# A change to a kernel

A Trainium2 kernel in raw Bass. Each change is traced through the code before it is run; then its result is given, and at the end why.

## The inputs

From the reference program:

~~~python
D_MODEL = 1024
BATCH = 1
SEQ = 512
DEPTH = 2
DEC_BATCH = 8
DEC_SEQ = 1
PAST_LEN = 1024
PAGE_SIZE = 128
DN_HEADS = 4
DN_DK = 128
DN_DV = 128
DN_CONV = 4
DN_CHUNK = 64
DA_HEADS = 4
DA_DH = 64
DA_DV = 2 * DA_DH
FFN_DIM = ((8 * D_MODEL // 3 + 127) // 128) * 128
PLE_DIM = 256
Q_BLOCK = 128
RMS_EPS = 1e-6
DN_QK = DN_HEADS * DN_DK
DN_V = DN_HEADS * DN_DV
DN_CONV_CH = 2 * DN_QK + DN_V
DA_QK = DA_HEADS * 2 * DA_DH
DA_V = DA_HEADS * DA_DV
IN_WIDTHS = (DN_CONV_CH, DN_V, DN_HEADS, DN_HEADS, DA_QK, DA_QK, DA_V, D_MODEL, D_MODEL)
D_IN = DN_CONV_CH + DN_V + 2 * DN_HEADS + 2 * DA_QK + DA_V + 2 * D_MODEL
kernel_name = "hybrid_deltanet_diffattn_macaron_step"
~~~

The reference program's inputs, by name, type and shape:

~~~text
x_prompt: float32 [1, 512, 1024]
x_sample: float32 [8, 1, 1024]
cache_k: float32 [2, 80, 128, 4, 128]
cache_v: float32 [2, 80, 128, 4, 128]
state_delta: float32 [2, 8, 4, 128, 128]
state_conv: float32 [2, 8, 3, 1536]
page_table: int32 [8, 8]
p_prompt: float32 [2, 1, 512, 256]
p_sample: float32 [2, 8, 1, 256]
norm_ffn1: float32 [2, 1024]
ffn1_w1: float32 [2, 1024, 2816]
ffn1_w3: float32 [2, 1024, 2816]
ffn1_w2: float32 [2, 2816, 1024]
norm_mix: float32 [2, 1024]
w_in: float32 [2, 1024, 5640]
dn_conv_w: float32 [2, 4, 1536]
dn_a_log: float32 [2, 4]
dn_dt_bias: float32 [2, 4]
dn_norm: float32 [2, 128]
da_lambda_q1: float32 [2, 64]
da_lambda_k1: float32 [2, 64]
da_lambda_q2: float32 [2, 64]
da_lambda_k2: float32 [2, 64]
da_norm: float32 [2, 128]
w_a: float32 [2, 512, 1024]
w_b: float32 [2, 512, 1024]
w_o: float32 [2, 1024, 1024]
norm_ffn2: float32 [2, 1024]
ffn2_w1: float32 [2, 1024, 2816]
ffn2_w3: float32 [2, 1024, 2816]
ffn2_w2: float32 [2, 2816, 1024]
norm_ple: float32 [2, 1024]
w_ple_gate: float32 [2, 1024, 1024]
w_ple: float32 [2, 256, 1024]
norm_final: float32 [1024]
~~~

## The kernel

This version passes the check below. Parts that the changes do not touch are left out, as marked.

~~~python
import math
from contextlib import ExitStack
import numpy as np
import concourse.bass as bass
from concourse import mybir
ALU = mybir.AluOpType
ACT = mybir.ActivationFunctionType
AXX = mybir.AxisListType.X
F32 = mybir.dt.float32
R32 = mybir.dt.float32r
I32 = mybir.dt.int32
P = 128
# ... lines 13 to 15 left out
NSEQ = 8
T = SEQ + NSEQ
HT = T // 2
DEPTH = 2
H = 4
# ... lines 21 to 52 left out
M_SEL = M_MAP + 2
M_HM = M_SEL + NSEQ * H
M_SM = M_HM + H
NCM = M_SM + 4
# ... lines 57 to 69 left out
def mixer_constants():
# ... lines 71 to 81 left out
    for l in range(LV):
        c[:, M_ML + CH * l:M_ML + CH * (l + 1)] = (x >> (l + 1) == r >> (l + 1)) & (x >> l & 1 == 1) & (r >> l & 1 == 0)
    c[:, M_I64:M_I64 + CH] = r == x
    d = np.arange(SEQ)[None, :] - (SEQ - P)
    c[:, M_DIST:M_DIST + SEQ] = np.where(d <= i, d - i, NEG)
    for h in range(H):
        slope = 2.0 ** (-8.0 * (h + 1) / H) / SCALE
        for m in range(2):
            for q in range(NSEQ):
                row = 32 * h + NSEQ * m + q
                c[row, M_BIAS:M_BIAS + PAST] = -slope * (PAST - np.arange(PAST))
                c[row, M_CMAT + q * H + h] = 1.0
                c[row, M_OWN + q] = 1.0
                c[row, M_MAP + m] = 1.0
    for g in range(4):
        for q in range(NSEQ):
            for h in range(H):
# ... lines 99 to 106 stand in the diff
        self.sem, self.steps, self.iters, self.bias, self.count = sem, steps, iters, bias, 0
    def at(self, step, layer, i=0):
        n = len(self.steps)
        return layer * (self.iters * n) + i * n + (self.bias + self.steps.index(step) + 1)
    def on(self, step, layer):
        self.count = self.count + 1
        assert self.at(step, layer) == self.bias + self.count, (step, layer, self.count)
        return self.sem
    def begin(self, layer, i=0):
        n = len(self.steps)
        return layer * (self.iters * n) + i * n + self.bias
def hybrid_trunk(nc, A, O):
    ctx = ExitStack()
    with ctx:
        base = [(nc.sbuf_base + 31) // 32 * 32]
        def at(name, shape, dt, offset):
            return nc.alloc_sbuf_tensor_at(name, shape, dt, offset=offset)
# ... lines 124 to 128 left out
            def sb(self, name, shape, dt=F32):
                t = at(name, shape, dt, self.at)
                self.at += size(shape)
                return t
        top = Region(base[0])
        sb = top.sb
        X = sb("X", [P, KD, T])
        h_at = top.at
        Hh = sb("Hh", [P, KD, T], R32)
        Hl = sb("Hl", [P, KD, T], R32)
# ... lines 139 to 142 left out
        whi = sb("whi", [P, 2, 2048], R32)
        wlo_at = top.at
        wlo = sb("wlo", [P, 2, 2048], R32)
# ... lines 146 to 155 left out
        PTl = at("PTl", [P, 2, T], R32, top.at - size([P, 2, T]))
# ... lines 157 to 160 left out
        PTh = at("PTh", [P, 2, T], R32, top.at - size([P, 2, T]))
        g_at = top.at
        Gh = sb("Gh", [P, KF, T], R32)
        Gl = sb("Gl", [P, KF, T], R32)
        assert top.at <= nc.sbuf_usable_end, (top.at, nc.sbuf_usable_end)
        end = nc.sbuf_usable_end
        mix = Region(g_at)
        U = mix.sb("U", [P, NU, T])
        cm_at = mix.at
        CM = mix.sb("CM", [P, NCM])
# ... lines 171 to 184 left out
        dv, qk, bk = (mix.sb(n, [P, NSEQ, H]) for n in ("dv", "qk", "bk"))
        ucol, ocol = mix.sb("ucol", [P, 4, H]), mix.sb("ocol", [P, 4, H])
# ... lines 187 to 189 left out
        Cm, Co = mix.sb("Cm", [P, NSEQ * H]), mix.sb("Co", [P, NSEQ * H])
        po, aq = mix.sb("po", [P, NSEQ, H]), mix.sb("aq", [P, H, NSEQ])
        mx, nm, sm, rc = (mix.sb(n, [P, 2, 2]) for n in ("mx", "nm", "sm", "rc"))
        rawtail = mix.sb("rawtail", [P, NCONV, 11])
        scr_at = mix.at
        s0 = Region(scr_at)
        wba = s0.sb("wba", [P, KD, 32])
        wbg = s0.sb("wbg", [P, KD, 32])
        BA = s0.sb("BA", [P, T])
        assert s0.at <= scr_at + 16384, s0.at - scr_at
        s1 = Region(scr_at + 16384)
        scin = s1.sb("scin", [P, NCONV, 24])
        csam = s1.sb("csam", [P, NCONV, NSEQ])
        ctmp = s1.sb("ctmp", [P, NCONV, NSEQ])
        G2 = [P, 2, SEQ]
        d = Region(scr_at)
# ... lines 206 to 211 stand in the diff
        x0 = Region(raw_at)
        st1 = x0.sb("st1", [P, 4, SEQ])
        Tm, W = x0.sb("Tm", G2), x0.sb("W", G2)
        sc = at("sc", [P, 2, 2, SEQ], F32, raw_at + 8192)
        hr = Region(h_at)
        Ke, Kd, Vt = (hr.sb(n, [P, 4, SEQ]) for n in ("Ke", "Kd", "Vt"))
        st0 = at("st0", [P, 4, SEQ], F32, hr.at)
        S, Sd, vn = hr.sb("S", [P, 2, H, P]), hr.sb("Sd", [P, H, P]), hr.sb("vn", [P, 2, 2 * P])
        srow = hr.sb("srow", [P, P])
        assert hr.at <= raw_at
        aT = at("aT", [P, 4, SEQ], F32, pt_at)
        assert tmp_at + size([P, 2, T]) >= pt_at + 8192
        st = (st0, st1)
        Lx, Lb = (at(n, [P, SEQ], F32, tmp_at + 2048 * m) for m, n in enumerate(("Lx", "Lb")))
        Zx, Eb = (at(n, [P, SEQ], F32, tb_at + 2048 * m) for m, n in enumerate(("Zx", "Eb")))
        Es = at("Es", [P, PAST], F32, tmp_at)
        Osb = at("Osb", [P, SEQ], F32, scr_at + 13312)
        bias = [at(f"bias{n}", [P, SEQ], F32, o) for n, o in enumerate((h_at + 2 * T * 4, scr_at + 13312))]
# ... lines 230 to 237 stand in the diff
        Mh = at("Mh", [P, KD, T], R32, g_at + 8 * T * 4)
        sg = at("sg", [P, 2, KD, T], F32, cm_at)
        Ml = at("Ml", [P, KD, T], R32, cm_at)
        assert cm_at + 2 * KD * T * 4 <= end
        z = Region(g_at)
        lrow = z.sb("lrow", [P, 8 * HD])
        lpr = z.sb("lpr", [P, 4 * HD])
        lsum = z.sb("lsum", [P, 4])
        pg = at("pg", [P, 2, 2, T], F32, g_at)
        pu = at("pu", [P, KD, T], F32, g_at + 4 * T * 4)
        yr = Region(g_at)
        yT = yr.sb("yT", [P, KD, T])
        ps = ctx.enter_context(nc.psum_tensor("ps", [P, 8, 512], F32))
        ident = CC[:, C_ID:C_ID + P]
        ones = CC[:, C_ONE:C_ONE + P]
        eps = CC[:, C_EPS:C_EPS + 1]
# ... lines 254 to 286 left out
        def track(name, steps, iters=1, bias=0):
            return Track(sem(name), steps.split(), iters, bias)
# ... lines 289 to 305 left out
        t_pe = track("t_pe", "ba tok gcum sab")
        t_dve = track("t_dve", "csam ba bt ax g kdx sexp sab")
        t_act = track("t_act", "csam w beta softplus decays asam")
        l_act = track("l_act", "sq0 sq1 rt0 rt1", 4)
        l_pe = track("l_pe", "sum0 sum1", 4)
        l_dve = track("l_dve", "n0 n1", 4)
        def per(steps, *of):
            return " ".join(f"{n}{g}" for g in of for n in steps.split())
        lv = " ".join(f"w{l}0 w{l}1 t{l}0 u{l}0 t{l}1 u{l}1" for l in levels[:-1])
        d_pe = track("d_pe", "e0 qk0 x00 x01 kt0 vt0 kt1 vt1 e1 qk1 x10 kt2 vt2 x11 kt3 vt3 u00 t00 u01 t01 "
                     + lv + " w50 w51 u50 u51 kc0 kc1 vn0 ds0 " + " ".join(f"vn{n} c{n - 1}" + (f" o{n // 2 - 1}" if n % 2 == 0 else "") + f" ds{n}" for n in range(1, 8)) + " c7 o3")
        d_dve = track("d_dve", "z0 lb0 at0 nt0 qd00 z1 qd01 ke0 kd0 ke1 kd1 lb1 at1 nt1 qd10 qd11 ke2 kd2 ke3 kd3 t00 t01 "
                      + " ".join(f"t{l}0 t{l}1" for l in levels[:-1]) + " kc0 kc1 " + " ".join(f"vn{n} s{n} sd{n}" for n in range(7)) + " vn7 s7")
        d_act = track("d_act", "l0 x00 x01 vt0 vt1 l1 x10 x11 vt2 vt3 u00 u01 "
                      + " ".join(f"w{l}0 w{l}1 u{l}0 u{l}1" for l in levels) + " " + " ".join(f"c{2 * p} c{2 * p + 1} o{p}" for p in range(4)))
        d_pool = track("d_pool", " ".join(f"m{l}0 m{l}1" for l in range(LV)))
        s_pe = track("s_pe", " ".join(f"q{b} r{b} t{b} o{b}0 o{b}1 o{b}2 o{b}3" for b in range(2)))
        s_dve = track("s_dve", "cols " + " ".join(f"z{b} q{b} u{b} x{b} m{b} o{b}0 o{b}1 o{b}2 o{b}3" for b in range(2)))
        s_pool = track("s_pool", "a0 a1")
        q_pe = track("q_pe", "k0 k1 own " + " ".join(f"k{j}" for j in range(2, 16)) + " p " + " ".join(f"v{j}" for j in range(16)) + " so")
        q_dve = track("q_dve", "qz own k0 max c pz o")
        q_act = track("q_act", "exp os")
        q_pool = track("q_pool", "qz pz")
        NI = 4 * H
        def item(i):
# ... lines 331 to 338 stand in the diff
        n_act = track("n_act", " ".join(f"rt{k - 1} sq{k} yh{k - 1}" if k else "sq0" for k in range(8)) + " rt7 yh7")
        n_pe = track("n_pe", " ".join(f"sum{k}" for k in range(8)))
        n_dve = track("n_dve", " ".join(f"y{k} yl{k}" for k in range(8)))
        g_act = track("g_act", " ".join(f"s{n}" for n in range(8)) + " h0 h1 h2 h3")
        g_dve = track("g_dve", "m0 l0 m1 l1 m2 l2 m3 l3")
        p_act = track("p_act", "hi")
        p_dve = track("p_dve", "lo")
        e_act = track("e_act", "s", 4)
        e_dve = track("e_dve", "x", 4)
        block = ctx.enter_context(nc.Block())
        def page_index(sp_, n):
            return sp_.value_load(pages[0:1, n:n + 1], min_val=0, max_val=A["cache_v"].shape[1] - 1)
        def cache_pages(sp_, cache, L, t, known):
            s, half = (t % NSEQ, t // NSEQ) if t < 16 else ((t - 16) // 2, t % 2)
            for g in range(4):
                n = s * NPAGE + half * 4 + g
                pg = known[n] if n in known else page_index(sp_, n)
# ... lines 356 to 360 left out
        def _(sp_):
# ... lines 362 to 381 left out
            def state_store(L, b):
                sp_.wait_ge(s_dve.sem, s_dve.at(f"o{b}3", L))
# ... lines 384 to 396 left out
            for L in range(DEPTH):
# ... lines 398 to 400 left out
                sp_.dma_start(CM[:, :], A["const_mix"]).then_inc(cm_load, 16)
# ... lines 402 to 439 left out
                sp_.wait_ge(d_dve.sem, d_dve.at("s7", L))
# ... lines 441 to 443 left out
                sp_.wait_ge(a_pe.sem, a_pe.at("at33", L))
                load(L, B_GATE + 1, 1, A["w_gate"][L, 1])
                sp_.wait_ge(a_pe.sem, a_pe.at("out3", L))
# ... lines 447 to 470 left out
        def eq(x):
            return x.unsqueeze(2).broadcast_to([x.shape[0], x.shape[1], P])
        def heads(x):
            return x.unsqueeze(1).broadcast_to([P, H, P])
# ... lines 475 to 484 left out
        def col4(x):
            return x.unsqueeze(2).broadcast_to([x.shape[0], x.shape[1], P])
        def grid(x):
            return x.rearrange("p (x a c) -> p a x c", x=4, a=2)
        def rows(o):
            return CM[:, o:o + CH].unsqueeze(1).broadcast_to([P, 2 * H, CH])
        def flat(x):
            return x.rearrange("p (a c) -> p a c", c=CH)
        def inner(x):
            return x.rearrange("p t h -> p (t h)").unsqueeze(2).broadcast_to([P, 2 * H, CH])
# ... lines 495 to 497 left out
        def _(pe):
# ... lines 499 to 585 left out
            def tr(out, in_, rows=P):
                return nc.tensor.transpose(out, in_, CC[0:rows, C_ID:C_ID + rows])
# ... lines 588 to 590 left out
            for L in range(DEPTH):
# ... lines 592 to 621 left out
                nc.tensor.matmul(ps[0:NSEQ, 6, 64:72], BA[:, SEQ:T], CC[:, C_FOLD:C_FOLD + 2 * H], start=True, stop=True
                                 ).then_inc(t_pe.on("tok", L), 1)
# ... lines 624 to 631 left out
                nc.tensor.matmul(ps[:, 7, 0:16], CM[:, M_UP:M_UP + P], gv, start=True, stop=True)
                nc.tensor.matmul(ps[:, 7, 16:32], CM[:, M_BD:M_BD + P], gv, start=True, stop=True)
                for b in range(2):
                    last = nc.tensor.matmul(ps[:, 7, 32 + 16 * b:48 + 16 * b], CM[:, M_HALF + P * b:M_HALF + P * (b + 1)], gv,
# ... lines 636 to 644 left out
                def decay(G):
                    pe.wait_ge(d_dve.sem, d_dve.at(f"z{G}", L))
# ... lines 647 to 650 left out
                    nc.tensor.matmul(ps[:, 4, :], CM[:, M_GT:M_GT + P], Zx[:, :], start=True, stop=True).then_inc(d_pe.on(f"e{G}", L), 1)
                def grams(G):
                    if G:
                        pe.wait_ge(d_dve.sem, d_dve.at("nt0", L))
# ... lines 655 to 663 left out
                def expand(G, b):
# ... lines 665 to 669 left out
                    nc.tensor.matmul(ps[:, 7, :], CM[:, M_HALF + P * b:M_HALF + P * (b + 1)], Zx[:, :], start=True, stop=True
                                     ).then_inc(d_pe.on(f"x{G}{b}", L), 1)
                def tokens(p):
# ... lines 673 to 675 left out
                    else:
                        pe.wait_ge(d_dve.sem, d_dve.at(f"kd{p - 2}", L))
                        pe.wait_ge(d_act.sem, d_act.at(f"vt{p - 2}", L))
                    for v in range(2):
# ... lines 680 to 683 left out
                        last.then_inc(d_pe.on(f"vt{p}" if v else f"kt{p}", L), 1)
# ... lines 685 to 691 left out
                def invert_first(G):
                    pe.wait_ge(d_pool.sem, d_pool.at(f"m0{G}", L))
                    if G:
                        pe.wait_ge(d_dve.sem, d_dve.at("kd3", L))
                        pe.wait_ge(d_act.sem, d_act.at("vt2", L))
                    else:
                        pe.wait_ge(d_act.sem, d_act.at("x11", L))
                        pe.wait_ge(d_dve.sem, d_dve.at("nt1", L))
# ... lines 700 to 702 left out
                    cells(TB[G], n0, lambda r, c: CM[r, M_I64:M_I64 + CH], None, False).then_inc(d_pe.on(f"t0{G}", L), 1)
                def invert_low(l, G):
                    pe.wait_ge(d_pool.sem, d_pool.at(f"m{l}{G}", L))
                    pe.wait_ge(d_dve.sem, d_dve.at(f"t{l - 1}{G}", L))
# ... lines 707 to 723 left out
                def state_read(b):
                    pe.wait_ge(st_load[b], L * 16 + 16)
                    pe.wait_ge(s_dve.sem, s_dve.at(f"z{b}", L))
                    if b:
                        pe.wait_ge(s_dve.sem, s_dve.at("o03", L))
                    else:
                        pe.wait_ge(d_act.sem, d_act.at("vt3", L))
                    for s in range(4):
                        for h in range(H):
                            o = P * s + 32 * h
                            last = nc.tensor.matmul(ps[32 * h:32 * h + 32, 3, 384:512], dqz[:, o:o + 32], st[b][:, s, h * P:(h + 1) * P],
                                                    start=s == 0, stop=s == 3)
                    last.then_inc(s_pe.on(f"q{b}", L), 1)
                def state_back(b):
                    pe.wait_ge(s_dve.sem, s_dve.at(f"q{b}", L))
                    last = tr(ps[:, 3, 384:512], srow[:, :])
                    if b == 0:
                        last = nc.tensor.matmul(ps[:, 3, 32:64], ones, qk[:, :, :].rearrange("p s h -> p (s h)"), start=True, stop=True)
# ... lines 742 to 749 stand in the diff
                                     ).then_inc(s_pe.on(f"o{b}{s}", L), 1)
                def own_score():
                    pe.wait_ge(q_dve.sem, q_dve.at("qz", L))
                    pe.wait_ge(d_act.sem, d_act.at("vt3", L))
                    for h in range(H):
                        last = nc.tensor.matmul(ps[32 * h:32 * h + 32, 3, 320:320 + NSEQ], qa[:, h, :], U[:, U_K + h, SEQ:T], start=True, stop=True)
                    last.then_inc(q_pe.on("own", L), 1)
                def key(t):
                    s, half = t % NSEQ, t // NSEQ
                    cache_ready(pe, L, t)
                    if s == 0 and half:
                        pe.wait_ge(q_dve.sem, q_dve.at("k0", L))
                    elif s == 0:
                        pe.wait_ge(q_dve.sem, q_dve.at("qz", L))
                        pe.wait_ge(d_dve.sem, d_dve.at("nt1", L))
                    for h in range(H):
# ... lines 766 to 769 left out
                def probs():
                    pe.wait_ge(q_dve.sem, q_dve.at("c", L))
                    pe.wait_ge(d_dve.sem, d_dve.at("kc0", L))
# ... lines 773 to 775 left out
                def value(j):
                    s, half = j // 2, j % 2
                    cache_ready(pe, L, 16 + j)
                    if j == 0:
                        pe.wait_ge(q_dve.sem, q_dve.at("pz", L))
                        pe.wait_ge(s_dve.sem, s_dve.at("o13", L))
# ... lines 782 to 785 left out
                def sample_out():
                    pe.wait_ge(q_act.sem, q_act.at("os", L))
                    for h in range(H):
                        last = nc.tensor.matmul(ps[:, 3, h * NSEQ:(h + 1) * NSEQ], Osb[:, h * P:(h + 1) * P],
                                                CM[:, M_SEL + h * NSEQ:M_SEL + (h + 1) * NSEQ], start=True, stop=True)
                    last.then_inc(q_pe.on("so", L), 1)
                def att_tok(h):
# ... lines 793 to 796 left out
                    for t in range(4):
                        last = tr(ps[:, 6, t * P:(t + 1) * P], U[:, U_V + h, t * P:(t + 1) * P])
                    last.then_inc(a_pe.on(f"vt{h}", L), 1)
                def att_scores(h, q):
                    n = (q + 1) * P
                    if h or q:
                        pe.wait_ge(a_dve.sem, a_dve.at(f"max{h}{q - 1}" if q else f"max{h - 1}3", L))
                    else:
                        pe.wait_ge(d_dve.sem, d_dve.at("kc0", L))
                    for m in range(2):
                        r = slice(HD * m, HD * (m + 1))
                        last = nc.tensor.matmul(ps[:, 4 + m, 0:n], U[r, U_Q + h, q * P:(q + 1) * P], U[r, U_K + h, 0:n],
                                                start=True, stop=True)
                    last.then_inc(a_pe.on(f"score{h}{q}", L), 1)
                def att_tr(h, q):
                    pe.wait_ge(a_dve.sem, a_dve.at(f"attn{h}{q}", L))
                    pe.wait_ge(a_act.sem, a_act.at(f"at{h}{q - 1}" if q else f"vt{h}", L))
                    for t in range(q + 1):
                        last = tr(ps[:, 6, t * P:(t + 1) * P], sc[:, q % 2, 0, t * P:(t + 1) * P])
                    last.then_inc(a_pe.on(f"at{h}{q}", L), 1)
                def att_out(h):
# ... lines 818 to 822 left out
                    last.then_inc(a_pe.on(f"out{h}", L), 1)
                def scan_new(n):
                    G, x = n // 4, n % 4
                    if n:
                        pe.wait_ge(d_dve.sem, d_dve.at(f"s{n - 1}", L))
                    else:
                        pe.wait_ge(d_dve.sem, d_dve.at("kc1", L))
                        pe.wait_ge(d_act.sem, d_act.at("u51", L))
                    for a in range(2):
                        for h in (2 * a, 2 * a + 1):
                            b = part(h % 2)
                            last = nc.tensor.matmul(ps[b, 0, wide(0, h)], Ui[b, G, cell(x, h)], Vt[b, n // 2, wide(n % 2, h)],
                                                    start=True, stop=n == 0)
                        if n:
                            for h in (2 * a, 2 * a + 1):
                                last = nc.tensor.matmul(ps[part(h % 2), 0, wide(0, h)], U[:, 4 + h, CH * n:CH * (n + 1)],
                                                        S[:, n % 2, turn(h), :], start=False, stop=True)
                    last.then_inc(d_pe.on(f"vn{n}", L), 1)
                def scan_state(n):
                    pe.wait_ge(d_dve.sem, d_dve.at(f"vn{n}", L))
                    if n:
                        pe.wait_ge(d_act.sem, d_act.at(f"c{n - 1}", L))
                    for h in range(H):
                        b = part(h % 2)
                        last = nc.tensor.matmul(ps[:, 1 + h % 2, wide(0, h)], Kd[b, n // 2, wide(n % 2, h)], vn[b, n % 2, wide(0, h)],
                                                start=True, stop=True)
                    last.then_inc(d_pe.on(f"ds{n}", L), 1)
                def scan_out(n):
                    G, x, y = n // 4, n % 4, n % 2
                    def out(h):
                        return ps[part(h % 2), 1 + y, 256 + h // 2 * P:256 + (h // 2 + 1) * P]
                    for a in range(2):
                        if n:
                            for h in (2 * a, 2 * a + 1):
                                nc.tensor.matmul(out(h), U[:, h, CH * n:CH * (n + 1)], S[:, n % 2, turn(h), :], start=True, stop=False)
                        for h in (2 * a, 2 * a + 1):
                            b = part(h % 2)
                            last = nc.tensor.matmul(out(h), attnT[b, G, cell(x, h)], vn[b, n % 2, wide(0, h)], start=n == 0, stop=True)
                    last.then_inc(d_pe.on(f"c{n}", L), 1)
                def scan_turn(p):
                    pe.wait_ge(d_act.sem, d_act.at(f"c{2 * p + 1}", L))
                    if p:
                        pe.wait_ge(a_act.sem, a_act.at(f"out{p - 1}", L))
                    else:
                        pe.wait_ge(q_dve.sem, q_dve.at("pz", L))
                    for t in range(4):
                        last = tr(ps[:, 7, t * P:(t + 1) * P], Vt[:, 0, t * P:(t + 1) * P])
                    last.then_inc(d_pe.on(f"o{p}", L), 1)
                decay(0)
# ... lines 872 to 912 left out
                    if l == 1:
                        state_outer(0, 1)
                    elif l == 2:
                        state_outer(0, 3)
                    elif l == 3:
                        state_back(1)
                    elif l == 4:
                        state_outer(1, 0)
                    else:
                        state_outer(1, 2)
                    if l < LV - 1:
                        key(3 * l + 3)
                    invert(l, 1)
                kcd(0)
                kcd(1)
                att_tok(0)
# ... lines 929 to 934 stand in the diff
                        att_tr(*divmod(i - 2, 4))
                    if i > 1 and i % 4 == 1:
                        scan_turn(i // 4 - 1)
                    if i < NI:
                        if i % 2:
                            scan_state(i // 2)
                        else:
                            scan_new(i // 2)
                    if i > 1 and i % 2 == 0 and i <= NI:
                        scan_out(i // 2 - 1)
# ... lines 945 to 951 stand in the diff
                sample_out()
                pe.wait_ge(d_dve.sem, d_dve.at("s7", L))
                pe.wait_ge(d_act.sem, d_act.at("o3", L))
                def head_sum(k):
                    pe.wait_ge(n_act.sem, n_act.at(f"sq{k}", L))
                    if k > 1:
                        pe.wait_ge(n_act.sem, n_act.at(f"rt{k - 2}", L))
                    else:
                        pe.wait_ge(a_act.sem, a_act.at("out3", L))
                    for c in range(2):
                        last = nc.tensor.matmul(ps[:, 4 + 2 * (k % 2) + c, 0:HT], ones, tb[:, k % 2, c * HT:(c + 1) * HT],
                                                start=True, stop=True)
                    last.then_inc(n_pe.on(f"sum{k}", L), 1)
                def gate_mid(j):
                    head_sum(j)
                    if j == 0:
# ... lines 968 to 1026 left out
        def split_chunk_dve(dve, L, nj, m, par):
# ... lines 1028 to 1031 left out
            nc.vector.scalar_tensor_tensor(out=col(Hl, m), in0=Xc(m), scalar=gain(L, nj, m), in1=col(Hh, m).bitcast(F32),
                                           op0=ALU.mult, op1=ALU.subtract).then_inc(h_ready, 1)
# ... lines 1034 to 1042 left out
        def _(act):
# ... lines 1044 to 1099 left out
            for L in range(DEPTH):
# ... lines 1101 to 1156 left out
                def decay(G):
                    act.wait_ge(d_pe.sem, d_pe.at(f"e{G}", L))
                    if G:
                        act.wait_ge(d_dve.sem, d_dve.at("nt0", L))
# ... lines 1161 to 1163 left out
                def expand(G, b):
                    act.wait_ge(d_pe.sem, d_pe.at(f"x{G}{b}", L))
                    if G or b:
                        act.wait_ge(d_dve.sem, d_dve.at("qd00" if b and not G else f"qd{G}0" if b else "qd01", L))
                    A_(Eb[:, :], ps[:, 7, :], ACT.Exp).then_inc(d_act.on(f"x{G}{b}", L), 1)
                def values(p):
                    act.wait_ge(d_pe.sem, d_pe.at(f"vt{p}", L))
                    A_(Vt[:, p, :], ps[:, 1 + 2 * (p % 2), :], ACT.Copy).then_inc(d_act.on(f"vt{p}", L), 1)
# ... lines 1172 to 1180 left out
                def att_tok(h):
                    act.wait_ge(a_pe.sem, a_pe.at(f"vt{h}", L))
                    if h > 1:
                        act.wait_ge(a_pe.sem, a_pe.at(f"out{h - 2}", L))
                    A_(vtok[:, h % 2, :], ps[:, 6, :], ACT.Copy).then_inc(a_act.on(f"vt{h}", L), 1)
# ... lines 1186 to 1192 left out
                def att_tr(h, q):
                    act.wait_ge(a_pe.sem, a_pe.at(f"at{h}{q}", L))
                    A_(aT[:, 0:q + 1, q * P:(q + 1) * P], ps[:, 6, 0:(q + 1) * P].rearrange("p (t c) -> p t c", c=P), ACT.Copy
                       ).then_inc(a_act.on(f"at{h}{q}", L), 1)
                def att_out(h):
                    act.wait_ge(a_pe.sem, a_pe.at(f"out{h}", L))
# ... lines 1199 to 1232 left out
                for i in range(NI + 2):
                    if i >= 6 and i % 4 == 2:
                        att_out((i - 6) // 4)
                    if i > 1:
                        att_tr(*divmod(i - 2, 4))
# ... lines 1238 to 1241 left out
                    if i < NI:
                        if i > 1 and i % 4 == 1:
                            att_tok(i // 4)
                        att_exp(*divmod(i, 4))
                        if i in (9, 11, 13):
                            normal((i - 9) // 2)
                    elif i == NI:
# ... lines 1249 to 1259 left out
                act.wait_ge(s_dve.sem, s_dve.at("o13", L))
# ... lines 1261 to 1347 left out
        def _(pool):
            for s_, v in ((split_done, FREE), (block_done, FREE), (evac, FREE), (h_ready, FREE), (gl_done, FREE), (cv_done, 2)):
                pool.sem_inc(s_, v)
            def lo(L, n, p, cols=2048):
                pool.wait_ge(hi_done, L * NB + n + 1)
                nc.gpsimd.tensor_tensor(wlo[:, p, 0:cols], raw[:, p, 0:cols], whi[:, p, 0:cols].bitcast(F32), ALU.subtract
# ... lines 1354 to 1358 left out
            def ffn(L, nb, hid):
                with pool.Fori(0, KF // 2) as i:
                    for p in range(2):
                        pool.wait_ge(gh_done, L * 2 * KF + 2 * i + (hid * KF + p + 1))
                        nc.gpsimd.tensor_tensor(col(Gl, 2 * i + p), tb[:, p, :], col(Gh, 2 * i + p).bitcast(F32), ALU.subtract
                                                ).then_inc(gl_done, 1)
            for L in range(DEPTH):
# ... lines 1366 to 1370 left out
                def mask(l, G):
# ... lines 1372 to 1374 left out
                    else:
                        pool.wait_ge(d_dve.sem, d_dve.at(f"nt{G}", L))
# ... lines 1377 to 1381 left out
                def decay(b):
                    pool.wait_ge(s_dve.sem, s_dve.at(f"x{b}", L))
                    x = st[b][:, :, :].rearrange("p s (h c) -> p (s h) c", h=H)
                    nc.gpsimd.tensor_tensor(x, x, col4(sab[:, 0, 4 * b:4 * b + 4, :].rearrange("p s h -> p (s h)"))
                                            .broadcast_to([P, 4 * H, P]), ALU.mult).then_inc(s_pool.on(f"a{b}", L), 1)
# ... lines 1387 to 1398 left out
                for h in range(H):
                    if h > 1:
                        pool.wait_ge(a_dve.sem, a_dve.at(f"max{h - 2}3", L))
                    elif h == 0:
                        pool.wait_ge(d_dve.sem, d_dve.at("kc1", L))
                    nc.gpsimd.tensor_scalar(bias[h % 2][:, :], CM[:, M_DIST:M_DIST + SEQ], CC[:, C_SLOPE + h:C_SLOPE + h + 1], None, ALU.mult
# ... lines 1405 to 1407 left out
        def _(dve):
            V = nc.vector
            def TT(out, a_, b_, op):
                return V.tensor_tensor(out, a_, b_, op)
            def done(L, n):
                dve.wait_ge(block_done, L * NB + n + (FREE + 1))
            def lo(L, n, p, cols=2048):
                dve.wait_ge(hi_done, L * NB + n + 1)
                TT(wlo[:, p, 0:cols], raw[:, p, 0:cols], whi[:, p, 0:cols].bitcast(F32), ALU.subtract).then_inc(split_done, 1)
# ... lines 1417 to 1421 left out
            def ffn(L, nb, ub, nj, hid):
# ... lines 1423 to 1449 left out
                if hid:
                    dve.wait_ge(p_act.sem, p_act.at("hi", L))
                    TT(PTl[:, :, :], PT[:, :, :], PTh[:, :, :].bitcast(F32), ALU.subtract).then_inc(p_dve.sem, 1)
# ... lines 1453 to 1462 left out
            TT(wlo[:, 0, 0:1024], raw[:, 0, 0:1024], whi[:, 0, 0:1024].bitcast(F32), ALU.subtract).then_inc(first_lo, 1)
            dve.wait_ge(par_load, 16)
            dve.wait_ge(hh_ready, 1)
            V.scalar_tensor_tensor(out=Hl[:, 0, :], in0=X[:, 0, :], scalar=gain(0, 0, 0), in1=Hh[:, 0, :].bitcast(F32),
                                   op0=ALU.mult, op1=ALU.subtract).then_inc(h_ready, 1)
            dve.wait_ge(hi_done, 1)
            TT(wlo[:, 0, 1024:2048], raw[:, 0, 1024:2048], whi[:, 0, 1024:2048].bitcast(F32), ALU.subtract).then_inc(split_done, 1)
# ... lines 1470 to 1482 left out
            TT(bcast[:, 0:2], lsum[:, 0:2], lsum[:, 2:4], ALU.subtract)
            dve.drain()
            TT(bcast[:, 0:2], bcast[:, 0:2], CC[:, C_LI:C_LI + 2], ALU.add)
            for L in range(DEPTH):
# ... lines 1487 to 1521 left out
                def taps(j):
                    o = L * (CONV * NCONV) + j * NCONV
                    return convw[:, o:o + NCONV].unsqueeze(2).broadcast_to([P, NCONV, NSEQ])
# ... lines 1525 to 1548 left out
                dve.wait_ge(t_pe.sem, t_pe.at("tok", L))
# ... lines 1550 to 1572 left out
                TT(kdx[:, :, :], ps[:, 7, 16:32].rearrange("p (c h) -> p c h", h=H), gcs[:, :, :], ALU.subtract
# ... lines 1574 to 1577 left out
                id8 = CC[0:NSEQ, C_ID:C_ID + NSEQ].unsqueeze(2).broadcast_to([NSEQ, NSEQ, H])
                for n, x in enumerate((sp, beta)):
                    last = TT(sexp[:, n, :, :], x[0:NSEQ, 4, :].unsqueeze(1).broadcast_to([NSEQ, NSEQ, H]), id8, ALU.mult)
# ... lines 1581 to 1587 left out
                def spread(G):
# ... lines 1589 to 1591 left out
                    TT(z, inner(g), rows(M_UPC), ALU.mult).then_inc(d_dve.on(f"z{G}", L), 1)
                def decays(G):
# ... lines 1594 to 1596 left out
                    TT(flat(Lb[:, :]), flat(Lx[:, :]), inner(negb[:, 2 * G:2 * G + 2, :]), ALU.mult).then_inc(d_dve.on(f"lb{G}", L), 1)
                    dve.wait_ge(d_pe.sem, d_pe.at(f"qk{G}", L))
                    gram = ps[:, 5:7, :].rearrange("p y (z a c) -> p (y z) a c", a=2, c=CH)
                    TT(flat(attnT[:, G, :]), flat(Lx[:, :]), gram[:, :, 0], ALU.mult).then_inc(d_dve.on(f"at{G}", L), 1)
                    dve.drain()
                    TT(flat(NT[:, G, :]), flat(Lb[:, :]), gram[:, :, 1], ALU.mult).then_inc(d_dve.on(f"nt{G}", L), 1)
                def queries(G, b):
                    dve.wait_ge(d_act.sem, d_act.at(f"x{G}{b}", L))
                    q = U[:, b:4:2, 256 * G:256 * (G + 1)].rearrange("p a (x c) -> p a x c", x=4)
                    TT(q, q, grid(Eb[:, :]), ALU.mult).then_inc(d_dve.on(f"qd{G}{b}", L), 1)
                def keys(p):
                    dve.wait_ge(d_pe.sem, d_pe.at(f"kt{p}", L))
                    k = bank4(2 * (p % 2))
                    TT(Ke[:, p, :].rearrange("p (h c) -> p h c", h=H), k, col4(egn[:, p, :]), ALU.mult).then_inc(d_dve.on(f"ke{p}", L), 1)
                    TT(Kd[:, p, :].rearrange("p (h c) -> p h c", h=H), k, col4(ekd[:, p, :]), ALU.mult).then_inc(d_dve.on(f"kd{p}", L), 1)
                def level(l, G):
                    dve.wait_ge(d_pe.sem, d_pe.at(f"t{l}{G}", L))
                    V.tensor_copy(Tm[:, G, :], ps[:, TB[G], :]).then_inc(d_dve.on(f"t{l}{G}", L), 1)
                def kcd(G):
# ... lines 1616 to 1619 left out
                    last.then_inc(d_dve.on(f"kc{G}", L), 1)
                def state_spread(b):
                    if b == 0:
                        dve.wait_ge(d_pe.sem, d_pe.at("vt3", L))
                        V.memset(dqz[:, :], 0.0)
                        dve.drain()
                    for s in range(4):
                        x = dqz[:, P * s:P * (s + 1)].rearrange("p (h c) -> p h c", c=32)
                        last = V.tensor_copy(x[:, :, 2 * s:2 * s + 2], dq[:, 4 * b + s, :, :])
                    last.then_inc(s_dve.on(f"z{b}", L), 1)
                def state_copy(b):
                    dve.wait_ge(s_pe.sem, s_pe.at(f"q{b}", L))
                    V.tensor_copy(srow[:, :], ps[:, 3, 384:512]).then_inc(s_dve.on(f"q{b}", L), 1)
                def state_new(b):
                    dve.wait_ge(s_pe.sem, s_pe.at(f"r{b}", L))
                    skq = ps[:, 3, 384:512].rearrange("p (h c) -> p h c", c=32)[:, :, 0:8].rearrange("p h (s a) -> p s h a", a=2)
                    a_ = sab[:, 0, 4 * b:4 * b + 4, :]
                    TT(ucol[:, :, :], skq[:, :, :, 0], a_, ALU.mult)
                    TT(ocol[:, :, :], skq[:, :, :, 1], a_, ALU.mult)
# ... lines 1639 to 1654 stand in the diff
                        dve.wait_ge(s_pool.sem, s_pool.at(f"a{b}", L))
                    dve.wait_ge(s_pe.sem, s_pe.at(f"o{b}{s}", L))
                    TT(st[b][:, s, :], st[b][:, s, :], ps[:, 3, :], ALU.add).then_inc(s_dve.on(f"o{b}{s}", L), 1)
                def query_mask():
                    dve.wait_ge(q_pool.sem, q_pool.at("qz", L))
                    v = qz[:, :].rearrange("p (s c) -> p s c", c=129)
                    for m in range(2):
                        r = slice(HD * m, HD * (m + 1))
                        V.tensor_copy(v[r, :, NSEQ * m:NSEQ * m + 97:32], U[r, U_Q:U_Q + H, SEQ:T].rearrange("p h s -> p s h"))
                        last = V.tensor_copy(qa[r, :, NSEQ * m:NSEQ * (m + 1)], U[r, U_Q:U_Q + H, SEQ:T])
                    last.then_inc(q_dve.on("qz", L), 1)
                def own_sum():
                    dve.wait_ge(s_pe.sem, s_pe.at("r0", L))
                    TT(ownx[:, :], CM[:, M_OWN:M_OWN + NSEQ], ps[:, 3, 320:320 + NSEQ], ALU.mult)
                    dve.drain()
                    V.reduce_sum(own[:, :], ownx[:, :], AXX).then_inc(q_dve.on("own", L), 1)
                def scores(half):
                    dve.wait_ge(q_pe.sem, q_pe.at(f"k{8 * half + 7}", L))
                    last = TT(Es[:, half * SEQ:(half + 1) * SEQ], CM[:, M_BIAS + half * SEQ:M_BIAS + (half + 1) * SEQ], ps[:, 6, :], ALU.add)
# ... lines 1674 to 1682 left out
                def coefs():
                    dve.wait_ge(q_act.sem, q_act.at("exp", L))
                    TT(ls[:, :], ls[:, :], eo[:, :], ALU.add)
                    V.scalar_tensor_tensor(out=cf[:, :], in0=CM[:, M_MAP + 1:M_MAP + 2], scalar=nlam[:, 0:1],
                                           in1=CM[:, M_MAP:M_MAP + 1], op0=ALU.mult, op1=ALU.add)
# ... lines 1688 to 1692 left out
                    V.tensor_scalar(Cm[:, :], CM[:, M_CMAT:M_CMAT + NSEQ * H], cf[:, 0:1], None, ALU.mult)
# ... lines 1694 to 1701 left out
                def att_max(h, q):
                    n = (q + 1) * P
                    dve.wait_ge(a_pe.sem, a_pe.at(f"score{h}{q}", L))
                    if q > 1:
                        dve.wait_ge(a_pe.sem, a_pe.at(f"at{h}{q - 2}", L))
                    elif h:
                        dve.wait_ge(a_pe.sem, a_pe.at(f"at{h - 1}{q + 2}", L))
                    if q == 0:
                        dve.wait_ge(a_pool.sem, a_pool.at(f"b{h}", L))
                    for m in range(2):
                        V.tensor_tensor_reduce(out=sc[:, q % 2, m, 0:n], in0=bias[h % 2][:, SEQ - n:SEQ], in1=ps[:, 4 + m, 0:n],
                                               scale=1.0, scalar=NEG, op0=ALU.add, op1=ALU.max, accum_out=mx[:, q % 2, m:m + 1])
                    dve.drain()
                    V.tensor_scalar(nm[:, q % 2, :], mx[:, q % 2, :], -SCALE, None, ALU.mult).then_inc(a_dve.on(f"max{h}{q}", L), 1)
                def att_probs(h, q):
                    n, j = (q + 1) * P, q % 2
                    dve.wait_ge(a_act.sem, a_act.at(f"exp{h}{q}", L))
                    V.reciprocal(rc[:, j, :], sm[:, j, :])
                    dve.drain()
                    TT(rc[:, j, 1:2], rc[:, j, 1:2], nlam[:, :], ALU.mult)
                    V.tensor_scalar(sc[:, j, 0, 0:n], sc[:, j, 0, 0:n], rc[:, j, 0:1], None, ALU.mult)
                    dve.drain()
                    V.scalar_tensor_tensor(out=sc[:, j, 0, 0:n], in0=sc[:, j, 1, 0:n], scalar=rc[:, j, 1:2], in1=sc[:, j, 0, 0:n],
                                           op0=ALU.mult, op1=ALU.add).then_inc(a_dve.on(f"attn{h}{q}", L), 1)
                def scan_new(n):
                    dve.wait_ge(d_pe.sem, d_pe.at(f"vn{n}", L))
                    b = beta[:, n // 2, 2 * (n % 2):2 * (n % 2) + 2]
                    TT(vn[:, n % 2, :].rearrange("p (a c) -> p a c", a=2), ps[:, 0, 0:256].rearrange("p (a c) -> p a c", a=2), col4(b), ALU.mult
                       ).then_inc(d_dve.on(f"vn{n}", L), 1)
                def scan_state(n):
# ... lines 1732 to 1739 left out
                    last.then_inc(d_dve.on(f"s{n}", L), 1)
                    if n < 7:
                        dve.drain()
                        TT(sd, new, dl[:, :, n + 1, :].unsqueeze(3).broadcast_to([P, 2, 2, P]), ALU.mult).then_inc(d_dve.on(f"sd{n}", L), 1)
# ... lines 1744 to 1748 left out
                V.tensor_copy(dv[:, :, :], U[:, 8:12, SEQ:T].rearrange("p h s -> p s h"))
                dve.drain()
                TT(bk[:, :, :], dq[:, :, :, 0], sab[:, 1, :, :], ALU.mult)
                TT(qk[:, :, :], dq[:, :, :, 0], dq[:, :, :, 1], ALU.mult).then_inc(s_dve.on("cols", L), 1)
# ... lines 1753 to 1788 left out
                    elif l == 3:
                        state_new(1)
                    elif l == 4:
                        state_add(1, 0)
                    if l < LV - 1:
                        level(l, 1)
                    if l == 3:
                        state_rows(1)
                scores(1)
                state_add(1, 1)
                state_add(1, 2)
                coefs()
                kcd(0)
                kcd(1)
                state_add(1, 3)
                prob_mask()
                dve.wait_ge(st_out[0], L * 16 + 16)
# ... lines 1806 to 1819 stand in the diff
                for m in range(KD):
                    dve.wait_ge(hg_done, L * KD + m + 1)
                    if m == 0:
                        dve.wait_ge(d_pe.sem, d_pe.at("o3", L))
                    V.scalar_tensor_tensor(out=Hl[:, m, :], in0=X[:, m, :], scalar=gain(L, 1, m), in1=Hh[:, m, :].bitcast(F32),
                                           op0=ALU.mult, op1=ALU.subtract).then_inc(hl_done, 1)
                dve.wait_ge(q_pe.sem, q_pe.at("v15", L))
                lo(L, B_GATE + 1, 1)
                dve.wait_ge(q_pe.sem, q_pe.at("so", L))
                TT(aq[:, :, :], U[:, U_V:U_V + 4, SEQ:T], po[:, :, :].rearrange("p s h -> p h s"), ALU.mult)
                dve.drain()
                TT(U[:, U_Q:U_Q + 4, SEQ:T], aq[:, :, :], ps[:, 3, 0:32].rearrange("p (h s) -> p h s", h=H), ALU.add
                   ).then_inc(q_dve.on("o", L), 1)
                dve.wait_ge(kv_out, L * 16 + 16)
                dve.wait_ge(tail_out, L * 32 + 32)
                dve.wait_ge(s_out, L * 32 + 32)
                dve.wait_ge(st_out[1], L * 16 + 16)
# ... lines 1837 to 1854 left out
                def head_low(k):
                    y = U[:, 8 + k if k < 4 else U_Q + k - 4, :]
                    dve.wait_ge(n_act.sem, n_act.at(f"yh{k}", L))
                    TT(Yl[:, k, :], y, Yh[:, k, :].bitcast(F32), ALU.subtract).then_inc(n_dve.on(f"yl{k}", L), 1)
# ... lines 1859 to 1866 left out
                for t, (i, j) in enumerate(AB):
# ... lines 1868 to 1876 left out
                    if j:
# ... lines 1878 to 1882 left out
                        TT(Ml[:, 2 * i:2 * i + 2, :], x, Mh[:, 2 * i:2 * i + 2, :].bitcast(F32), ALU.subtract
# ... lines 1884 to 1906 left out
                def low(m):
                    dve.wait_ge(hh_ready, L * NH + KD * 4 + m + 1)
                    V.scalar_tensor_tensor(out=Hl[:, m, :], in0=X[:, m, :], scalar=gain(L, 4, m), in1=Hh[:, m, :].bitcast(F32),
                                           op0=ALU.mult, op1=ALU.subtract).then_inc(h_ready, 1)
# ... lines 1911 to 1986 left out
def layout(a):
# ... lines 1988 to 1994 left out
    both = np.stack([a["dn_a_log"], a["dn_dt_bias"]])
    halves = np.repeat(both.reshape(2, DEPTH, 1, H // 2, 2).repeat(8, 2).reshape(2 * DEPTH, 16, 2).transpose(2, 0, 1), CH, 0)
    whole = np.broadcast_to(both.reshape(1, 2 * DEPTH, H), (P, 2 * DEPTH, H))
    gate = np.concatenate([halves, whole], 2).reshape(P, 4 * NV)
    lam = np.broadcast_to(np.concatenate(lam), (P, 8 * HD))
# ... lines 2000 to 2044 left out
~~~

## The check

Each version is built for the chip and then run in the instruction-level simulator with its race detector on. The run must end, and the outputs must be finite and agree with the reference within bounds. A version can fail by a data race, a semaphore race, a deadlock, NaN or inf, wrong values, a read of memory that it has not written, or a refusal by the build. The simulator fills memory that was never written with NaN and refuses most reads of bytes that still belong to an earlier tile. The race detector takes semaphore waits and drains, with what follows from them, as order. Queue order serves between TensorE's matmuls and transposes, except in the row-tile case below; on another engine it does not order a compute instruction's write after an earlier compute instruction's read, whatever the distance. It also counts as data races, when nothing orders them, two engines on one PSUM bank and 32-partition quadrant, reads included; two matmuls from different row tiles of one tiling mode into one bank and quadrant; and two Pool instructions in which different Q7 cores both read or both write the same 16 partitions, the cores being counted from each operand's start partition. A wait on an engine's compute instruction covers its earlier compute instructions. Most reads of SBUF or PSUM bytes last written under another tensor's name are refused, padding included.

## Change 1, to the kernel above

~~~diff
--- before.py
+++ after.py
@@ -99,8 +99,8 @@
                 c[32 * g + q * H + h, M_SEL + h * NSEQ + q] = 1.0
     for q in range(4):
         for h in range(H):
-            c[q * H + h, M_HM + h] = 1.0
-            c[q * H + h, M_SM + q] = 1.0
+            c[q * H + h:3 * 4 * H:4 * H, M_HM + h] = 1.0
+            c[q * H + h:3 * 4 * H:4 * H, M_SM + q] = 1.0
     return c
 class Track:
     def __init__(self, sem, steps, iters, bias):
@@ -206,6 +206,8 @@
         Ui, NT = d.sb("Ui", G2), d.sb("NT", G2)
         NTl = d.sb("NTl", [P, 2, 2, SEQ])
         attnT = d.sb("attnT", G2)
+        bk3 = d.sb("bk3", [P, 3, 4, H])
+        u3 = d.sb("u3", [P, 3, 4, H])
         assert d.at <= end, (d.at, end)
         Sfin = at("Sfin", [P, H, P], F32, scr_at)
         Pz = at("Pz", [P, NPAGE, 288], F32, scr_at + 4096)
@@ -230,8 +232,9 @@
         qz = at("qz", [P, NSEQ * 129], F32, pt_at)
         vtok = at("vtok", [P, 2, SEQ], F32, tb_at)
         dqz = at("dqz", [P, SEQ], F32, g_at + 8 * T * 4)
-        bkm = at("bkm", [16, 4, P], F32, g_at + (8 + 3) * T * 4)
-        Uz = at("Uz", [16, H, P], F32, g_at + (8 + 2) * T * 4)
+        R3 = 3 * 4 * H
+        bkm = at("bkm", [R3, 4, P], R32, g_at + (8 + 3) * T * 4)
+        Uz = at("Uz", [R3, H, P], R32, g_at + (8 + 2) * T * 4)
         kb = [at(f"kb{n}", [P, 4, SEQ], F32, o) for n, o in enumerate((whi_at, wlo_at, whi_at + 8192, wlo_at + 8192))]
         Yh = at("Yh", [P, KD, T], R32, g_at)
         Yl = at("Yl", [P, KD, T], R32, g_at + U_K * T * 4)
@@ -331,8 +334,8 @@
             return f"{i // 4}{i % 4}"
         def stage(i, turned, tok, now, out):
             return ((f" {out}{(i - 6) // 4}" if i >= 6 and i % 4 == 2 else "") + (f" {turned}{item(i - 2)}" if i > 1 else "")
-                    + (f" {tok}{i // 4}" if i < NI and i % 4 == 1 and i > 1 else "") + (f" {now}{item(i)}" if i < NI else ""))
-        a_pe = track("a_pe", "vt0" + "".join(stage(i, "at", "vt", "score", "out") for i in range(NI + 2)) + " out3")
+                    + (f" {tok}{i // 4}" if i < NI and i % 4 == 1 and i > 1 else "") + (f" {now}{item(i)}" if now and i < NI else ""))
+        a_pe = track("a_pe", "vt0" + "".join((f" score{item(i)}" if i < NI else "") + stage(i, "at", "vt", "", "out") for i in range(NI + 2)) + " out3")
         a_dve = track("a_dve", " ".join((f"max{item(i)}" if i < NI else "") + (f" attn{item(i - 1)}" if i else "") for i in range(NI + 1)))
         a_act = track("a_act", "vt0" + "".join(stage(i, "at", "vt", "exp", "out") for i in range(NI + 2)) + " out3")
         a_pool = track("a_pool", " ".join(f"b{h}" for h in range(H)))
@@ -742,8 +745,8 @@
                     last.then_inc(s_pe.on(f"r{b}", L), 1)
                 def state_turn(b):
                     pe.wait_ge(s_dve.sem, s_dve.at(f"u{b}", L))
-                    tr(ps[0:16, 3, 64:192], bk[:, 4 * b:4 * b + 4, :].rearrange("p s h -> p (s h)"))
-                    tr(ps[0:16, 3, 192:320], ucol[:, :, :].rearrange("p s h -> p (s h)")).then_inc(s_pe.on(f"t{b}", L), 1)
+                    tr(ps[0:R3, 3, 64:192], bk3[:, :, :, :].rearrange("p r s h -> p (r s h)"))
+                    tr(ps[0:R3, 3, 192:320], u3[:, :, :, :].rearrange("p r s h -> p (r s h)")).then_inc(s_pe.on(f"t{b}", L), 1)
                 def state_outer(b, s):
                     pe.wait_ge(s_dve.sem, s_dve.at(f"o{b}{s - 1}" if s else f"m{b}", L))
                     nc.tensor.matmul(ps[:, 3, :], bkm[:, s, :], Uz[:, :, :].rearrange("p h c -> p (h c)"), start=True, stop=True
@@ -929,6 +932,8 @@
                 state_outer(1, 3)
                 probs()
                 for i in range(NI + 2):
+                    if i < NI:
+                        att_scores(*divmod(i, 4))
                     if i >= 6 and i % 4 == 2:
                         att_out((i - 6) // 4)
                     if i > 1:
@@ -945,7 +950,6 @@
                     if i < NI:
                         if i > 1 and i % 4 == 1:
                             att_tok(i // 4)
-                        att_scores(*divmod(i, 4))
                     for j in range(sum(VALUES[0:i]), sum(VALUES[0:i + 1])):
                         value(j)
                 att_out(H - 1)
@@ -1639,16 +1643,24 @@
                     if b == 0:
                         TT(qk[:, :, :], ps[:, 3, 32:64].rearrange("p (s h) -> p s h", h=H), sab[:, 1, :, :], ALU.mult)
                     dve.drain()
-                    TT(ucol[:, :, :], dv[:, 4 * b:4 * b + 4, :], ucol[:, :, :], ALU.subtract).then_inc(s_dve.on(f"u{b}", L), 1)
-                    dve.drain()
+                    TT(ucol[:, :, :], dv[:, 4 * b:4 * b + 4, :], ucol[:, :, :], ALU.subtract)
+                    bkb = bk[:, 4 * b:4 * b + 4, :]
+                    V.tensor_copy(bk3[:, 0, :, :].bitcast(R32), bkb)
+                    V.tensor_copy(bk3[:, 1, :, :].bitcast(R32), bkb)
+                    dve.drain()
+                    V.tensor_copy(u3[:, 0, :, :].bitcast(R32), ucol[:, :, :])
+                    V.tensor_copy(u3[:, 2, :, :].bitcast(R32), ucol[:, :, :])
+                    TT(bk3[:, 2, :, :], bkb, bk3[:, 0, :, :], ALU.subtract)
+                    dve.drain()
+                    TT(u3[:, 1, :, :], ucol[:, :, :], u3[:, 0, :, :], ALU.subtract).then_inc(s_dve.on(f"u{b}", L), 1)
                     TT(aq[:, :, 0:4].rearrange("p h s -> p s h"), ucol[:, :, :], qk[:, 4 * b:4 * b + 4, :], ALU.mult)
                     dve.drain()
                     TT(U[:, 8:12, SEQ + 4 * b:SEQ + 4 * b + 4], ocol[:, :, :].rearrange("p s h -> p h s"), aq[:, :, 0:4], ALU.add
                        ).then_inc(s_dve.on(f"x{b}", L), 1)
                 def state_rows(b):
                     dve.wait_ge(s_pe.sem, s_pe.at(f"t{b}", L))
-                    TT(bkm[:, :, :], ps[0:16, 3, 64:192].unsqueeze(1).broadcast_to([16, 4, P]), col4(CM[0:16, M_SM:M_SM + 4]), ALU.mult)
-                    TT(Uz[:, :, :], ps[0:16, 3, 192:320].unsqueeze(1).broadcast_to([16, H, P]), col4(CM[0:16, M_HM:M_HM + H]), ALU.mult
+                    TT(bkm[:, :, :], ps[0:R3, 3, 64:192].unsqueeze(1).broadcast_to([R3, 4, P]), col4(CM[0:R3, M_SM:M_SM + 4]), ALU.mult)
+                    TT(Uz[:, :, :], ps[0:R3, 3, 192:320].unsqueeze(1).broadcast_to([R3, H, P]), col4(CM[0:R3, M_HM:M_HM + H]), ALU.mult
                        ).then_inc(s_dve.on(f"m{b}", L), 1)
                 def state_add(b, s):
                     if s == 0:
@@ -1806,14 +1818,14 @@
                 dve.wait_ge(d_pe.sem, d_pe.at("u51", L))
                 for i in range(NI + 1):
                     if i < NI:
+                        att_max(*divmod(i, 4))
+                    if i:
+                        att_probs(*divmod(i - 1, 4))
+                    if i < NI:
                         if i % 2:
                             scan_state(i // 2)
                         else:
                             scan_new(i // 2)
-                    if i < NI:
-                        att_max(*divmod(i, 4))
-                    if i:
-                        att_probs(*divmod(i - 1, 4))
                 dve.wait_ge(q_pe.sem, q_pe.at("v13", L))
                 dve.wait_ge(split_done, L * NB + (B_GATE + FREE))
                 lo(L, B_GATE, 0)
~~~

### Trace

1. Hunks in order.
- H1: `M_HM`, `M_SM` constant columns are filled on rows q*4+h, +16, +32 (48 rows instead of 16).
- H2: new F32 tiles `bk3`, `u3`, [P,3,4,4], in region `d` after `attnT`.
- H3: `bkm`, `Uz` go from 16 partitions F32 to 48 partitions R32, same offsets.
- H4: the `a_pe` step list puts `score{i}` first in each stage.
- H5: `state_turn` transposes `bk3`, `u3` into `ps[0:48, 3, 64:320]`.
- H6, H7: PE `att_scores` moves from the end to the head of trip i; banks 4, 5.
- H8: DVE `state_new` fills `bk3`, `u3`; the `u{b}` increment moves to the last new subtract; `state_rows` covers 48 partitions.
- H9: DVE `att_max`, `att_probs` move ahead of `scan_new`/`scan_state`.

2. Build: track asserts. The new `a_pe` list per stage is score, out, at, vt. The PE loop issues `att_scores`, `att_out`, `att_tr`, later `att_tok`: the same order. `a_act` passes `now="exp"`, so its list is unchanged. `a_dve` (max i, attn i-1) and `d_dve` (vn, s, sd) are separate semaphores and each keeps its own order under H9. The asserts in `Track.on` hold.

3. Space. `bk3` and `u3` add 2 × 192 = 384 bytes per partition. Region `d` held `Ui` 4096, `NT` 4096, `NTl` 8192, `attnT` 4096 = 20480 bytes, so they sit at `scr_at` + 20480..20864. `end - scr_at` cannot be formed from the printed lines. `s1` starts at +16384 and holds `scin` NCONV×96 bytes, `csam` and `ctmp` NCONV×32 each; with NCONV = 1536/128 = 12 that is 1920 bytes, ending at +18304. `Osb` and `bias1` end at +15360. `Pz` ends at 4096 + 8×288×4 = 13312. No printed tensor overlaps the new tiles. `bkm` and `Uz` keep 2048 bytes per partition within a slot of T×4 = 2080.

4. Who writes the new bytes first? `state_new` writes all three slices of both tiles under their own names before `u{b}`; `state_turn` waits on `u{b}`. In `state_new(1)` the rewrite follows DVE's wait on `t0` in `state_rows(0)`, which covers both transposes of b=0. The new partitions 16:48 of `bkm`/`Uz` lie inside `U`, in slots 8+3 and 8+2, next to `dqz` at slot 8. Partitions 0:16 of these bytes were already free at that time. `U[:, 8:12, SEQ:T]` starts 2048 bytes into each slot and is not touched.

5. Same-engine order in `state_new`. The `ucol` subtract is followed by a drain before the `u3` copies read it. `bk3[:, 2]` reads `bk3[:, 0]`, written before that drain. `u3[:, 1]` reads `u3[:, 0]`, with the second drain between them. The `aq` multiply reads `ucol`, two drains after its write, and writes a different tile than the subtract in front. The removed drain is thus replaced. The wait on `u{b}` covers the earlier copies.

6. PSUM bank 3. The transposes now write quadrants 0 and 1, columns 64:320, and `state_rows` reads them. Other bank 3 users include `state_back`, `own_score` (columns 320:328) and `state_outer`, which write all four quadrants, and `state_copy`, `own_sum`, `state_add`, which read all four. Anything that could collide in quadrant 1 also touches quadrant 0, where the ordering existed. The columns are disjoint from 32:64, 320:328 and 384:512. Each transpose is a single start-and-stop write, and the `state_read` group has ended before `u{b}` can be raised.

7. Values. Rows 0:16 pair bk-high with u-high, rows 16:32 bk-high with u-low, rows 32:48 bk-low with u-high. The masks `c[q*H+h:48:16]` select rows q*4+h, +16, +32, matching `(r s h)`. The sum is the product less the low×low term. If the R32 copy did not round, the low parts are zero.

8. Legality. `state_outer` now has both operands R32, K=48, M=128, N=512, written by DVE as R32 tiles, as `Hl` is by `scalar_tensor_tensor`. Both start at partition 0, so the row tile is at 0. The Trainium skill page on PSUM notes that float32r matmuls force the full column group; M=128 fills it. `bk3` slices written through an R32 view are read as F32 by a transpose; the Trainium skill does not say whether the build objects, nor whether K=48 is allowed for R32.

9. Deadlock, by trips. PE trip i begins with score(i), which needs DVE max(i-1). DVE trip i-1 begins with max(i-1), needing score(i-1), at(i-3) and, for q=0, pool `b{h}`.
- i=0: score00 waits on `kc0`; DVE max00 waits on score00 and `b0` (pool waits on `kc1`); PE `scan_new(0)` waits on `kc1`, `u51`; DVE scan follows `vn0`.
- i=1: score01 needs max00, done. DVE attn00 needs exp00, whose ACT trip 0 depends only on max00 as far as printed. PE `scan_state(0)` needs DVE `vn0` of trip 0.
- i=2: `att_tr(0,0)` needs attn00 from DVE trip 1; `scan_new(1)` needs `s0`, end of DVE trip 1, after PE `ds0`.
- i=5: score11, at03, then `scan_turn(0)` needs ACT `c1` from PE `scan_out(1)` of trip 4. at03 needs attn03 from DVE trip 4.
- i=8: `b2` needs max03, DVE trip 3.
- DVE attn(i-1) needs exp(i-1), behind ACT at(i-3), vt of PE trip i-1 and copies `c` of earlier PE trips. ACT lines 1238-1241 and `att_exp` are left out. ACT used to reach exp(i) after PE's whole trip i; it still depends on PE trip i at most, and DVE needs it in trip i+1, while PE trip i needs only DVE trips up to i-1 and `vn` from them. No cycle forms.
- i=16, 17: DVE attn33, PE at32, at33.

10. Races from the reorder. Banks 4, 5: score(i) waits on max(i-1); score00 waits on `kc0` and comes after `probs()` in the PE queue, still before `scan_new(0)`. Formerly the `kc1` and `u51` waits of `scan_new(0)` preceded score00; now they do not. Does `kcd(1)` on DVE or an ACT `u5x` copy read bank 4 or 5? Those bodies and `TB` are left out. PE `kcd(1)` and `att_tok(0)` precede with unseen waits; the explicit `kc0` wait suggests bank 4 or 5 belongs to G=0, which the printed lines do not prove. `sc`: max(i) waits on at(i-2) explicitly. It sits at `raw_at` + 8192, over `Tm`/`W`; DVE's wait on `d_pe` `u51` before the loop orders PE's reads, but PE `kcd` lines are unseen. Previously DVE's wait on `vn0` covered PE `kc0`, `kc1`; now score00 is issued after both and the wait on it covers them, and DVE `kcd` waits come first as well. `mx`, `nm`, `rc` keep their relative order. max00 reading banks 4, 5 previously followed ACT `u51` through `vn0`; this shares the open question above.

11. Weighing. No printed line yields a fault. The riskiest new access is score00 writing banks 4 and 5 without the `kc1`/`u51` waits ahead; it is closed, as far as printed, by `pe.wait_ge(d_dve.sem, d_dve.at("kc0", L))`. Second come a build refusal of the R32 matmul with K=48 and the space assert. The forecast is a pass.

Verdict before the run: it passes the check (chance of passing: 62 in 100).

### Result

The version failed with a data race.

~~~text
PsumBankConflict: PSUM bank conflict (core 0): PE WRITE(ps) and the earlier DVE READ(ps) both use PSUM bank 2, partitions 0-31, and nothing orders them: the earlier instruction is DVE instruction #560 and engine PE is only synchronized with DVE instructions through #559.
Prior Instruction I-18760 : DVE TensorTensor wait:S[d_pe]>=76 out=[dt.float32@Sfin_119_set:[[512, 128], [1, 512]]] in=[dt.float32@Sd_130_set:[[512, 128], [1, 512]], dt.float32@ps_set+512:[[4096, 128], [512, 2], [1, 256]]] op=AluOpType.add  update:S[d_dve]++1
Current Instruction I-6611 :  PE Matmult out=[dt.float32@ps_set+1280:[[4096, 64], [1, 128]]] in=[dt.float32@S_129_set+512:[[1024, 128], [1, 128]], dt.float32@U_69_set+448:[[14560, 128], [1, 64]]] start_tensor_calc=True stop_tensor_calc=False tile_size=(128, 64) tile_position=(0, 0) 
~~~

## Trying a fix

The DVE side is `s7`: it writes `Sfin` and reads `ps` banks 1 and 2, with `d_pe` at 76, which is `ds7` in layer 0. The PE side is the first matmul of `scan_out(7)`: `U` offset 448 is 64 × 7, and `ps` offset 1280 is bank 2, column 256. In trip 16 no `scan_new` waits on `s7`. Its cover was `att_tr(3, 2)`, waiting on `attn32`. H9 put `attn32` ahead of `scan_state(7)` in DVE trip 15, so the wait stops one instruction short, likely #559. For n below 7, `scan_new(n + 1)` precedes `scan_out(n)` and waits on `s{n}`. The repair must order each output write after the state read. A wait inside `scan_out` does so and keeps the new attention order.

~~~diff
--- before.py
+++ after.py
@@ -853,4 +853,5 @@
                 def scan_out(n):
                     G, x, y = n // 4, n % 4, n % 2
+                    pe.wait_ge(d_dve.sem, d_dve.at(f"s{n}", L))
                     def out(h):
                         return ps[part(h % 2), 1 + y, 256 + h // 2 * P:256 + (h // 2 + 1) * P]
~~~

`scan_out(7)` now follows the read by `s7`; ACT's copy of the same banks waits on `c7` and follows too. For smaller n the wait is already met. No cycle arises: `s7` needs `ds7` from PE trip 15 and `attn32`, both independent of trip 16. No count or space changes. The remaining risk is a second order that H9 removed in left-out lines, or wrong values from the R32 rows, which this run did not reach to compare. Chance of passing: 83 in 100.

The patched version passed the check.

The pass confirms that `scan_out(7)` lacked the order after `s7`; the patch cures this and gives up no part of the change. For n below 7 the new wait repeats the one in `scan_new(n + 1)`, so it adds no order. The count to `ds7` and ACT's wait on `c7` lean on left-out lines. R32 rounding and K=48 were not tested alone, and the patched version was not run on a chip.

## Why change 1 failed

The rule comes from the check: two engines on one bank and quadrant need an order, reads included. The Trainium skill page "PSUM — Partial Sum Buffer" agrees. Disjoint columns still collide, raising an error and giving the reader wrong data. On a chip the result would be at risk whenever the two overlap in time (not run). Before the change, the DVE queue issued `scan_state(7)` ahead of `att_probs(3, 2)`.

The trace in hindsight. Step 9 reached the trip and passed over it: "i=16, 17: DVE attn33, PE at32, at33." It omitted `scan_out(7)`, which `i % 2 == 0 and i <= NI` issues at i=16, and asked only about deadlock. Step 10, "Races from the reorder", examined banks 4 and 5, `sc` and the small statistics, and never visited banks 1 and 2.

The printed code let the fault be inferred. The body of DVE `scan_state` is left out, but its step `s7` has to consume what PE `scan_state(7)` leaves in PSUM, and `scan_out` had no wait of its own. Step 11's "No printed line yields a fault" is therefore false.

The risks ranked there (score00, R32 with K=48, space) stand unchanged in the patched version, so the check accepts them; on the chip they were not run.

To carry over. When steps are reordered in one engine's queue, list what each wait on the moved steps used to cover and look for consumers with no wait of their own. Check the first and last loop trips too, where a guard may drop the instruction whose wait gave the order.
